# Lifetimes of the second block's gain, gate and statistics buffers in SBUF, and the early gpsimd loads around the last MLP of the first block

A Trainium2 kernel in raw Bass, reviewed for correctness before it was run.

## The reference

~~~python
import jax, jax.numpy as jnp
from jax import lax
import numpy as np
import math
D_MODEL = 1024
BATCH = 1
SEQ = 256
DEPTH = 2
CHUNK = 64
EPS = 1e-6
HEAD_DIM = 64
ATTN_WIDTH = D_MODEL // 2
ATTN_HEADS = ATTN_WIDTH // HEAD_DIM
ROPE_DIM = HEAD_DIM // 4
ROPE_THETA = 500000.0
IDX_HEADS = 4
IDX_DIM = 64
IDX_SCALE = (IDX_DIM ** -0.5) * (IDX_HEADS ** -0.5)
TOPK_MAX = 256
QBLOCK = 64
CONV_WIDTH = D_MODEL // 2
CONV_GROUPS = 8
CONV_K = 3
N_BRANCH = 2
MLP_HIDDEN = 4 * D_MODEL
PROJ_SIZES = (ATTN_WIDTH, ATTN_WIDTH, ATTN_WIDTH, IDX_HEADS * IDX_DIM, IDX_DIM, IDX_HEADS,
              CONV_WIDTH, CONV_WIDTH, CONV_WIDTH, N_BRANCH * D_MODEL)
IN_COLS = sum(PROJ_SIZES)
def rmsnorm(x, g):
    xf = x.astype(jnp.float32)
    y = xf * lax.rsqrt(jnp.mean(xf * xf, axis=-1, keepdims=True) + EPS)
    return (y * g.astype(jnp.float32)).astype(x.dtype)
def rope_tables(T):
    inv = 1.0 / (ROPE_THETA ** (jnp.arange(0, ROPE_DIM, 2, dtype=jnp.float32) / ROPE_DIM))
    ang = jnp.arange(T, dtype=jnp.float32)[:, None] * inv[None, :]
    return jnp.cos(ang), jnp.sin(ang)
def apply_partial_rope(x, cos, sin):
    half = ROPE_DIM // 2
    xr = x[..., :ROPE_DIM].astype(jnp.float32)
    x1, x2 = xr[..., :half], xr[..., half:]
    c = cos[None, :, None, :]
    s = sin[None, :, None, :]
    rot = jnp.concatenate([x1 * c - x2 * s, x2 * c + x1 * s], axis=-1)
    return jnp.concatenate([rot.astype(x.dtype), x[..., ROPE_DIM:]], axis=-1)
def dsa_attention(q, k, v, iq, ik, iw):
    B, T, H, Dh = q.shape
    topk = min(TOPK_MAX, T // 4)
    nblk = T // QBLOCK
    key_pos = jnp.arange(T)
    scale = Dh ** -0.5
    ikf = ik.astype(jnp.float32)
    def block(i):
        t0 = i * QBLOCK
        qb = lax.dynamic_slice_in_dim(q, t0, QBLOCK, axis=1)
        iqb = lax.dynamic_slice_in_dim(iq, t0, QBLOCK, axis=1).astype(jnp.float32)
        iwb = lax.dynamic_slice_in_dim(iw, t0, QBLOCK, axis=1).astype(jnp.float32)
        tpos = t0 + jnp.arange(QBLOCK)
        limit = (tpos // CHUNK + 1) * CHUNK
        admissible = key_pos[None, :] < limit[:, None]
        logits = jnp.einsum('bthd,bsd->bths', iqb, ikf)
        score = jnp.einsum('bths,bth->bts', jax.nn.relu(logits), iwb) * IDX_SCALE
        score = jnp.where(admissible[None], score, -jnp.inf)
        _, idx = lax.top_k(score, topk)
        valid = idx < limit[None, :, None]
        kg = jax.vmap(lambda kk, ii: kk[ii])(k, idx)
        vg = jax.vmap(lambda vv, ii: vv[ii])(v, idx)
        s = jnp.einsum('bthd,btkhd->bthk', qb, kg).astype(jnp.float32) * scale
        s = jnp.where(valid[:, :, None, :], s, -jnp.inf)
        p = jax.nn.softmax(s, axis=-1).astype(v.dtype)
        return jnp.einsum('bthk,btkhd->bthd', p, vg)
    out = lax.map(block, jnp.arange(nblk))
    return out.transpose(1, 0, 2, 3, 4).reshape(B, T, H * Dh)
def short_conv(xc, conv_w):
    T = xc.shape[1]
    xp = jnp.pad(xc, ((0, 0), (CONV_K - 1, 0), (0, 0)))
    out = xp[:, 0:T] * conv_w[0]
    for j in range(1, CONV_K):
        out = out + xp[:, j:j + T] * conv_w[j]
    return out
def first_inputs(seed: int = 0) -> dict:
    key = jax.random.key(seed)
    ks = jax.random.split(key, 12)
    f32 = jnp.float32
    x = jax.random.normal(ks[0], (BATCH, SEQ, D_MODEL), f32)
    norm_mix = 1.0 + 0.02 * jax.random.normal(ks[1], (DEPTH, D_MODEL), f32)
    w_in = jax.random.normal(ks[2], (DEPTH, D_MODEL, IN_COLS), f32) * D_MODEL ** -0.5
    conv_w = jax.random.normal(ks[3], (DEPTH, CONV_K, CONV_WIDTH), f32) * CONV_K ** -0.5
    w_attn_out = jax.random.normal(ks[4], (DEPTH, ATTN_WIDTH, D_MODEL), f32) * ATTN_WIDTH ** -0.5
    w_conv_out = jax.random.normal(ks[5], (DEPTH, CONV_WIDTH, D_MODEL), f32) * CONV_WIDTH ** -0.5
    w_mix_out = jax.random.normal(ks[6], (DEPTH, D_MODEL, D_MODEL), f32) * D_MODEL ** -0.5
    norm_mlp = 1.0 + 0.02 * jax.random.normal(ks[7], (DEPTH, D_MODEL), f32)
    w_mlp_up = jax.random.normal(ks[8], (DEPTH, D_MODEL, MLP_HIDDEN), f32) * D_MODEL ** -0.5
    w_mlp_down = jax.random.normal(ks[9], (DEPTH, MLP_HIDDEN, D_MODEL), f32) * MLP_HIDDEN ** -0.5
    norm_final = 1.0 + 0.02 * jax.random.normal(ks[10], (D_MODEL,), f32)
    return {"x": x, "norm_mix": norm_mix, "w_in": w_in, "conv_w": conv_w,
            "w_attn_out": w_attn_out, "w_conv_out": w_conv_out, "w_mix_out": w_mix_out,
            "norm_mlp": norm_mlp, "w_mlp_up": w_mlp_up, "w_mlp_down": w_mlp_down,
            "norm_final": norm_final}
def first_block(x, norm_mix, w_in, conv_w, w_attn_out, w_conv_out, w_mix_out,
              norm_mlp, w_mlp_up, w_mlp_down, norm_final):
    B, T, D = x.shape
    cos, sin = rope_tables(T)
    offsets = np.cumsum(PROJ_SIZES)[:-1].tolist()
    for l in range(DEPTH):
        u = rmsnorm(x, norm_mix[l])
        proj = u @ w_in[l]
        q, k, v, iq, ik, iw, cB, cC, ch, g = jnp.split(proj, offsets, axis=-1)
        q = apply_partial_rope(q.reshape(B, T, ATTN_HEADS, HEAD_DIM), cos, sin)
        k = apply_partial_rope(k.reshape(B, T, ATTN_HEADS, HEAD_DIM), cos, sin)
        v = v.reshape(B, T, ATTN_HEADS, HEAD_DIM)
        iq = apply_partial_rope(iq.reshape(B, T, IDX_HEADS, IDX_DIM), cos, sin)
        ik = apply_partial_rope(ik[:, :, None, :], cos, sin)[:, :, 0, :]
        y_attn = dsa_attention(q, k, v, iq, ik, iw) @ w_attn_out[l]
        y_conv = (cB * short_conv(cC * ch, conv_w[l])) @ w_conv_out[l]
        gates = jax.nn.sigmoid(g.reshape(B, T, N_BRANCH, D))
        merged = gates[:, :, 0] * y_attn + gates[:, :, 1] * y_conv
        x = x + merged @ w_mix_out[l]
        u = rmsnorm(x, norm_mlp[l])
        x = x + jnp.square(jax.nn.relu(u @ w_mlp_up[l])) @ w_mlp_down[l]
    return rmsnorm(x, norm_final)
DEPTH_2 = 1
N_HEADS_A = 8
N_KV_A = 2
GROUP_A = N_HEADS_A // N_KV_A
N_HEADS_B = 8
WINDOW = 128
WIN_BLOCK = 128
T5_BUCKETS = 32
T5_MAX_DIST = 128
GRID_W = 64
NA_ROWS = 8
NA_COLS = 16
PEER_HEADS = 8
PEER_KEYS = 128
N_EXPERTS = PEER_KEYS * PEER_KEYS
PEER_QDIM = 256
PEER_HALF = PEER_QDIM // 2
PEER_TOPK = 16
PEER_CHUNK = 128
NEG = -1e30
W_QA = N_HEADS_A * HEAD_DIM
W_KVA = N_KV_A * HEAD_DIM
W_B = N_HEADS_B * HEAD_DIM
D_MIX = W_QA + W_B
D_IN = W_QA + 2 * W_KVA + 3 * W_B
IN_SPLITS = [W_QA, W_QA + W_KVA, W_QA + 2 * W_KVA, W_QA + 2 * W_KVA + W_B, W_QA + 2 * W_KVA + 2 * W_B]
def rms_norm(x, g):
    xf = x.astype(jnp.float32)
    y = xf * lax.rsqrt(jnp.mean(xf * xf, axis=-1, keepdims=True) + EPS)
    return (y * g.astype(jnp.float32)).astype(x.dtype)
def modulate(h, shift, scale):
    return h * (1.0 + scale[:, None, :]) + shift[:, None, :]
def t5_bucket(rel):
    half = T5_BUCKETS // 2
    max_exact = half // 2
    ret = jnp.where(rel > 0, half, 0)
    n = jnp.abs(rel)
    nf = jnp.maximum(n, 1).astype(jnp.float32)
    large = max_exact + (jnp.log(nf / max_exact) / math.log(T5_MAX_DIST / max_exact)
                         * (half - max_exact)).astype(jnp.int32)
    large = jnp.minimum(large, half - 1)
    return ret + jnp.where(n < max_exact, n, large)
def windowed_gqa(q, k, v, sink, t5_table):
    B, S = q.shape[0], q.shape[1]
    nb = S // WIN_BLOCK
    span = WIN_BLOCK + 2 * WINDOW
    pad = ((0, 0), (WINDOW, WINDOW), (0, 0), (0, 0))
    k_pad = jnp.pad(k, pad)
    v_pad = jnp.pad(v, pad)
    i = jnp.arange(WIN_BLOCK)[:, None]
    j = jnp.arange(span)[None, :]
    rel = j - WINDOW - i
    band = jnp.abs(rel) <= WINDOW
    bias = t5_table[t5_bucket(rel)].transpose(2, 0, 1).astype(jnp.float32)
    scale = HEAD_DIM ** -0.5
    sink_f = sink.astype(jnp.float32)
    def block(b):
        qb = lax.dynamic_slice_in_dim(q, b * WIN_BLOCK, WIN_BLOCK, axis=1)
        qb = qb.reshape(B, WIN_BLOCK, N_KV_A, GROUP_A, HEAD_DIM)
        kb = lax.dynamic_slice_in_dim(k_pad, b * WIN_BLOCK, span, axis=1)
        vb = lax.dynamic_slice_in_dim(v_pad, b * WIN_BLOCK, span, axis=1)
        s = jnp.einsum('bqgrd,bkgd->bgrqk', qb, kb).astype(jnp.float32)
        s = s.reshape(B, N_HEADS_A, WIN_BLOCK, span) * scale + bias
        kpos = b * WIN_BLOCK - WINDOW + jnp.arange(span)
        valid = band & ((kpos >= 0) & (kpos < S))[None, :]
        s = jnp.where(valid, s, NEG)
        sink_col = jnp.broadcast_to(sink_f[None, :, None, None], (B, N_HEADS_A, WIN_BLOCK, 1))
        p = jax.nn.softmax(jnp.concatenate([s, sink_col], axis=-1), axis=-1)[..., :span]
        p = p.astype(v.dtype).reshape(B, N_KV_A, GROUP_A, WIN_BLOCK, span)
        o = jnp.einsum('bgrqk,bkgd->bqgrd', p, vb)
        return o.reshape(B, WIN_BLOCK, N_HEADS_A * HEAD_DIM)
    out = lax.map(block, jnp.arange(nb))
    return out.transpose(1, 0, 2, 3).reshape(B, S, N_HEADS_A * HEAD_DIM)
def neighbourhood_attention(q, k, v, rpb):
    B, S = q.shape[0], q.shape[1]
    rows = S // GRID_W
    kr = min(NA_ROWS, rows)
    q_g = q.reshape(B, rows, GRID_W, N_HEADS_B, HEAD_DIM)
    k_g = k.reshape(B, rows, GRID_W, N_HEADS_B, HEAD_DIM)
    v_g = v.reshape(B, rows, GRID_W, N_HEADS_B, HEAD_DIM)
    cols = jnp.arange(GRID_W)
    col_start = jnp.clip(cols - NA_COLS // 2, 0, GRID_W - NA_COLS)
    col_idx = col_start[:, None] + jnp.arange(NA_COLS)[None, :]
    col_off = col_idx - cols[:, None] + (NA_COLS - 1)
    scale = HEAD_DIM ** -0.5
    rpb_f = rpb.astype(jnp.float32)
    def row_block(r):
        rs = jnp.clip(r - kr // 2, 0, rows - kr)
        q_r = lax.dynamic_index_in_dim(q_g, r, axis=1, keepdims=False)
        k_band = lax.dynamic_slice_in_dim(k_g, rs, kr, axis=1)
        v_band = lax.dynamic_slice_in_dim(v_g, rs, kr, axis=1)
        k_win = k_band[:, :, col_idx]
        v_win = v_band[:, :, col_idx]
        s = jnp.einsum('bchd,bkcwhd->bhckw', q_r, k_win).astype(jnp.float32) * scale
        row_off = rs + jnp.arange(kr) - r + (NA_ROWS - 1)
        bias = rpb_f[:, row_off[None, :, None], col_off[:, None, :]]
        s = (s + bias[None]).reshape(B, N_HEADS_B, GRID_W, kr * NA_COLS)
        p = jax.nn.softmax(s, axis=-1).reshape(B, N_HEADS_B, GRID_W, kr, NA_COLS).astype(v.dtype)
        return jnp.einsum('bhckw,bkcwhd->bchd', p, v_win)
    out = lax.map(row_block, jnp.arange(rows))
    return out.transpose(1, 0, 2, 3, 4).reshape(B, S, N_HEADS_B * HEAD_DIM)
def peer(h, w_query, sub_keys, u_experts, v_experts):
    B, S, D = h.shape
    tokens = h.reshape(B * S // PEER_CHUNK, PEER_CHUNK, D)
    def chunk(xc):
        qh = (xc @ w_query).reshape(PEER_CHUNK, PEER_HEADS, PEER_QDIM)
        s1 = jnp.einsum('thd,hnd->thn', qh[..., :PEER_HALF], sub_keys[:, 0]).astype(jnp.float32)
        s2 = jnp.einsum('thd,hnd->thn', qh[..., PEER_HALF:], sub_keys[:, 1]).astype(jnp.float32)
        v1, i1 = lax.top_k(s1, PEER_TOPK)
        v2, i2 = lax.top_k(s2, PEER_TOPK)
        cand = (v1[..., :, None] + v2[..., None, :]).reshape(PEER_CHUNK, PEER_HEADS, PEER_TOPK * PEER_TOPK)
        vs, ci = lax.top_k(cand, PEER_TOPK)
        e1 = jnp.take_along_axis(i1, ci // PEER_TOPK, axis=-1)
        e2 = jnp.take_along_axis(i2, ci % PEER_TOPK, axis=-1)
        idx = e1 * PEER_KEYS + e2
        g = jax.nn.softmax(vs, axis=-1)
        u_sel = u_experts[idx]
        v_sel = v_experts[idx]
        z = jnp.einsum('td,thkd->thk', xc, u_sel)
        a = (jax.nn.gelu(z.astype(jnp.float32)) * g).astype(xc.dtype)
        return jnp.einsum('thk,thkd->td', a, v_sel)
    out = lax.map(chunk, tokens)
    return out.reshape(B, S, D)
def second_inputs(seed: int = 0) -> dict:
    key = jax.random.key(seed)
    ks = jax.random.split(key, 20)
    f32 = jnp.float32
    D = D_MODEL
    nrm = lambda k, shape, s: jax.random.normal(k, shape, f32) * s
    return {
        "x": nrm(ks[0], (BATCH, SEQ, D), 1.0),
        "c": nrm(ks[1], (BATCH, D), 1.0),
        "w_ada": nrm(ks[2], (DEPTH_2, D, 6 * D), 0.5 * D ** -0.5),
        "b_ada": nrm(ks[3], (DEPTH_2, 6 * D), 0.02),
        "norm1_g": 1.0 + nrm(ks[4], (DEPTH_2, D), 0.02),
        "w_in": nrm(ks[5], (DEPTH_2, D, D_IN), D ** -0.5),
        "sink_a": nrm(ks[6], (DEPTH_2, N_HEADS_A), 0.5),
        "t5_table": nrm(ks[7], (T5_BUCKETS, N_HEADS_A), 0.3),
        "rpb_b": nrm(ks[8], (DEPTH_2, N_HEADS_B, 2 * NA_ROWS - 1, 2 * NA_COLS - 1), 0.3),
        "out_norm_a": 1.0 + nrm(ks[9], (DEPTH_2, W_QA), 0.02),
        "out_norm_b": 1.0 + nrm(ks[10], (DEPTH_2, W_B), 0.02),
        "w_out": nrm(ks[11], (DEPTH_2, D_MIX, D), D_MIX ** -0.5),
        "norm2_g": 1.0 + nrm(ks[12], (DEPTH_2, D), 0.02),
        "w_query": nrm(ks[13], (DEPTH_2, D, PEER_HEADS * PEER_QDIM), D ** -0.5),
        "sub_keys": nrm(ks[14], (DEPTH_2, PEER_HEADS, 2, PEER_KEYS, PEER_HALF), PEER_HALF ** -0.5),
        "u_experts": nrm(ks[15], (DEPTH_2, N_EXPERTS, D), D ** -0.5),
        "v_experts": nrm(ks[16], (DEPTH_2, N_EXPERTS, D), 1.0),
        "final_g": 1.0 + nrm(ks[17], (D,), 0.02),
    }
def second_block(x, c, w_ada, b_ada, norm1_g, w_in, sink_a, t5_table, rpb_b, out_norm_a, out_norm_b,
              w_out, norm2_g, w_query, sub_keys, u_experts, v_experts, final_g):
    B, S, D = x.shape
    c_act = jax.nn.silu(c)
    for layer in range(DEPTH_2):
        ada = c_act @ w_ada[layer] + b_ada[layer]
        shift1, scale1, gate1, shift2, scale2, gate2 = jnp.split(ada, 6, axis=-1)
        h = modulate(rms_norm(x, norm1_g[layer]), shift1, scale1)
        proj = h @ w_in[layer]
        qa, ka, va, qb, kb, vb = jnp.split(proj, IN_SPLITS, axis=-1)
        o_a = windowed_gqa(qa.reshape(B, S, N_HEADS_A, HEAD_DIM),
                           ka.reshape(B, S, N_KV_A, HEAD_DIM),
                           va.reshape(B, S, N_KV_A, HEAD_DIM),
                           sink_a[layer], t5_table)
        o_b = neighbourhood_attention(qb.reshape(B, S, N_HEADS_B, HEAD_DIM),
                                      kb.reshape(B, S, N_HEADS_B, HEAD_DIM),
                                      vb.reshape(B, S, N_HEADS_B, HEAD_DIM),
                                      rpb_b[layer])
        mixed = jnp.concatenate([rms_norm(o_a, out_norm_a[layer]),
                                 rms_norm(o_b, out_norm_b[layer])], axis=-1)
        x = x + gate1[:, None, :] * (mixed @ w_out[layer])
        h2 = modulate(rms_norm(x, norm2_g[layer]), shift2, scale2)
        x = x + gate2[:, None, :] * peer(h2, w_query[layer], sub_keys[layer],
                                          u_experts[layer], v_experts[layer])
    return rms_norm(x, final_g)
def setup_inputs(seed=0):
    out = dict(first_inputs(seed))
    for name, value in second_inputs(seed + 1).items():
        if name != "x":
            out[name + "_2"] = value
    return out
def reference(
    x, norm_mix, w_in, conv_w, w_attn_out, w_conv_out, w_mix_out, norm_mlp, w_mlp_up,
    w_mlp_down, norm_final, c_2, w_ada_2, b_ada_2, norm1_g_2, w_in_2, sink_a_2, t5_table_2,
    rpb_b_2, out_norm_a_2, out_norm_b_2, w_out_2, norm2_g_2, w_query_2, sub_keys_2, u_experts_2,
    v_experts_2, final_g_2,
):
    x = first_block(
        x, norm_mix, w_in, conv_w, w_attn_out, w_conv_out, w_mix_out, norm_mlp, w_mlp_up,
        w_mlp_down, norm_final,
    )
    return second_block(
        x, c_2, w_ada_2, b_ada_2, norm1_g_2, w_in_2, sink_a_2, t5_table_2, rpb_b_2,
        out_norm_a_2, out_norm_b_2, w_out_2, norm2_g_2, w_query_2, sub_keys_2, u_experts_2,
        v_experts_2, final_g_2,
    )
_drawn_inputs = setup_inputs
def setup_inputs(seed=0):
    import zlib
    import numpy as np
    out = dict(_drawn_inputs(seed))
    spreads = {}
    factors = {'norm1_g_2': 4.387,
     'sink_a_2': 64.0,
     'out_norm_a_2': 58.667,
     'out_norm_b_2': 51.328,
     'final_g_2': 23.235,
     'norm2_g_2': 13.419}
    for name, (base, spread) in spreads.items():
        noise = np.random.default_rng([zlib.crc32(name.encode()), seed]).standard_normal(out[name].shape)
        drawn = base * np.exp(spread * noise) if base else spread * noise
        out[name] = __import__('jax').numpy.asarray(drawn.astype(out[name].dtype))
    for name, factor in factors.items():
        out[name] = (out[name] * factor).astype(out[name].dtype)
    return out
~~~

## The kernel before

This version failed with a data race:

~~~text
RaceCondition: Single-core race (core 0)
WRITE(gate) without proper synchronization with prior op WRITE(gcol) that updates s_gain2 to 16, but this WRITE only waited on s_gain2 >= 0. Both are SDMA packets (numbered per (queue, engine) ring, over the whole run, in the order their producers registered them): prior is packets on SWDGE queue 0 (qPoolDynamic) engines 0,1,2,3,4,5,6,7,8,9,10,11,12,13,14,15 (#53 on engine 0); current is packets on SWDGE queue 0 (qPoolDynamic) engines 0,1,2,3,4,5,6,7,8,9,10,11,12,13,14,15 (#57 on engine 0): same ring (engine 0), but no packet from #53 up to (not including) #57 carries DMB or WB, and a bit on t [cut]
Prior Instruction I-7674 :  PL DMACopy wait:S[s_relu]>=33 out=[dt.float32@gcol_set:[[16, 128], [1, 16]]] in=[dt.float32@gain_cols_set:[[16, 128], [1, 16]]] queue=qPoolDynamic mode=Copy oob_is_err=True cce_op=AluOpType.bypass single_packet=False ant_dge_precooked=False  update:S[s_gain2]+=16
Current Instruction I-7681 :  PL DMACopy wait:S[s_ada]>=22 out=[dt.float32@gate_set+1024:[[4096, 128], [1, 1024]]] in=[dt.float32@w_ada_set+3276800:[[1024, 128], [1, 1024]]] queue=qPoolDynamic mode=Copy oob_is_err=True cce_op=AluOpType.bypass single_packet=False ant_dge_precooked=False  update:S[s_wada1]+=16
~~~

Parts that the change does not touch are left out, as marked.

~~~python
import math
import numpy as np
from contextlib import ExitStack
import concourse.bass as bass
from concourse import mybir
F32 = mybir.dt.float32
F32R = mybir.dt.float32r
U32 = mybir.dt.uint32
ALU = mybir.AluOpType
ACT = mybir.ActivationFunctionType
AX = mybir.AxisListType
ENG = mybir.EngineType
P = 128
T, D = 256, 1024
NT, KD = T // P, D // P
LAYERS = 2
H, DH = 8, 64
W = H * DH
KW = W // P
IH = 4
TOPK = T // 4
CHUNK = 64
TAPS = 3
HID = 4 * D
KH = HID // P
ROPE, ROPE_THETA = DH // 4, 500000.0
EPS = 1e-6
WINDOW, T5_BUCKETS, T5_MAX = 128, 32, 128
GRID_W, NA_ROWS, NA_COLS = 64, 8, 16
ROWS = T // GRID_W
PH, PK, PT = 8, 128, 16
BIAS_W = T + P
T5_W = BIAS_W + P
NA_DR = 2 * ROWS - 1
ROOT_GUESS = float(0x5F3759DF)
BIG = 1e30
OUT_OF_BLOCK = -3.0e38
TAKEN = -3.4e38
PIECE = 1024
RING = 4
AHEAD = 3
N_LAYER = 59 + 2 * KH
ADA_GROUPS = 6
ADA_RING = 4
ADA_PER_LAYER = ADA_GROUPS // LAYERS
N_MIXER2 = 18 + KD
N_QUERY = 2 * PH
N_PIECES = LAYERS * N_LAYER + N_MIXER2 + N_QUERY + 2 * PK
SEL_PIECES = 8
FIRST = PH * SEL_PIECES + RING
# ... lines 51 to 73 left out
def build(nc, stream, x_in, gains2, gain_cols, conv_w, w_ada, b_ada, c_cols, kept_in, rope_in, na_mask_in,
          t5_in, t5_hot, rpb_pad, sinks, sub_keys, gain_out, out):
    ctx = ExitStack()
    with ctx:
        def sb(c, name, shape, dt=F32):
            return c.enter_context(nc.sbuf_tensor(name, shape, dt))
        def sem(name):
            return ctx.enter_context(nc.semaphore(name))
        t5_dram = nc.dram_tensor("t5_by_distance", [1, H * T5_W], F32, kind="Internal").ap()
        t5_rows = nc.dram_tensor("t5_rows", [P, H * T5_W], F32, kind="Internal").ap()
        rpb_rows = nc.dram_tensor("rpb_rows", [GRID_W, H * NA_DR * P], F32, kind="Internal").ap()
        x_dram = nc.dram_tensor("x_parked", [NT, P, D], F32, kind="Internal").ap()
        ada_dram = nc.dram_tensor("ada_rows", [ADA_GROUPS, D], F32, kind="Internal").ap()
# ... lines 87 to 102 left out
        bank = [ctx.enter_context(nc.psum_tensor(f"bank{i}", [P, 512], F32)) for i in range(8)]
# ... lines 104 to 136 left out
        PE = Line(nc.tensor, sem("s_pe"))
        AC = Line(nc.scalar, sem("s_ac"))
        VE = Line(nc.vector, sem("s_ve"))
        lines = (PE, AC, VE)
        compute = bass.OrderedEngineSet([ENG.PE, ENG.Activation, ENG.DVE])
        V, S, M, G = nc.vector, nc.scalar, nc.tensor, nc.gpsimd
# ... lines 143 to 313 left out
                marks[1][0] = add_chunk(x, 1, 0, scale)
                yield
                marks[1][1] = add_chunk(x, 1, 1, scale)
                yield
            splits = held_pieces(count, lhs, acc, steps())
            for k in range(4):
                turn(k, 1)
            for k in range(4, 7):
                turn(k, 0)
            for k in range(4):
                lower(k)
            for k in range(4, 7):
                turn(k, 1)
            turn(7, 0)
            turn(7, 1)
            for k in range(4, KD):
                lower(k)
            for c in splits:
                split(c)
            got_sums[0] = squares(x, space_junk, 5, marks, 1)
            return ready
        def acc_banks():
            for b in range(4):
                take(b)
            return [[bank[0][:, :], bank[1][:, :]], [bank[2][:, :], bank[3][:, :]]]
        SAME_GROUP = [slice(h, h + 2) for h in range(0, H, 2)]
        SAME_PARITY = [slice(h, h + 3, 2) for h in (0, 1, 4, 5)]
        def attention(tt, nk, q, k, v, bias, bias_mark, buf, o, marks, pairs, sink=None):
            p, pt = buf["p"], buf["pt"]
            mx, nm, sm, ri, es = (buf["rows"][:, j, :] for j in range(5))
            for hp in range(H // 2):
                sbank = buf["score_banks"][hp]
                take(sbank)
                PE.wait(*marks)
                for e, h in enumerate(range(H)[pairs[hp]]):
                    i = M.matmul(bank[sbank][:, e * nk:(e + 1) * nk], q(h), k(h), start=True, stop=True,
                                 skip_group_check=True)
                m = PE.done(i)
                m = VE.go((m, *bias_mark, buf.get("p_free")), V.scalar_tensor_tensor,
                          p[:, pairs[hp], 0:nk],
                          bank[sbank][:, 0:2 * nk].rearrange("p (a n) -> p a n", a=2),
                          rm[:, 2, tt:tt + 1], bias(pairs[hp]), ALU.mult, ALU.add)
                free[sbank] = (m,)
                if hp % 2:
                    yield
            if sink is None:
                m = VE.go((m,), V.tensor_reduce, nm, p[:, :, 0:nk], AX.X, ALU.max, negate=True)
            else:
                m = VE.go((m,), V.tensor_reduce, mx, p[:, :, 0:nk], AX.X, ALU.max)
                m = VE.go((m,), V.tensor_tensor, mx, mx, sink, ALU.max)
                m = VE.go((m,), V.tensor_scalar, nm, mx, -1.0, None, ALU.mult)
                m = VE.go((m,), V.tensor_tensor, es, sink, nm, ALU.add)
            yield
            if sink is not None:
                e_m = AC.go((m,), S.activation, es, es, ACT.Exp)
            for h in range(H):
                m1 = AC.go((m,), S.activation, p[:, h, 0:nk], p[:, h, 0:nk], ACT.Exp,
                           bias=nm[:, h:h + 1], accum_out=sm[:, h:h + 1])
                if h % 3 == 2:
                    yield
            if sink is not None:
                m = VE.go((m1, e_m), V.tensor_tensor, sm, sm, es, ALU.add)
                m = VE.go((m,), V.reciprocal, ri, sm)
            else:
                m = VE.go((m1,), V.reciprocal, ri, sm)
            yield
            n = 0
            for kt in range(nk // P):
                for g in range(2):
                    b = buf["turn_banks"][n % 2]
                    t = transposes(b, [p[:, h, kt * P:(kt + 1) * P] for h in range(4 * g, 4 * g + 4)],
                                   (m1,))
                    dst = pt[:, kt, 4 * g:4 * g + 4, :]
                    src = bank[b][:, :].rearrange("p (h n) -> p h n", h=4)
                    if n % 2:
                        e1 = VE.go((t, buf.get("pt_free")), V.tensor_copy, dst, src)
                    else:
                        e1 = AC.go((t, buf.get("pt_free")), S.activation, dst, src, ACT.Copy)
                    free[b] = (e1,)
                    PE_marks = buf.setdefault("pt_marks", {})
                    PE_marks[n] = e1
                    n += 1
                yield
            buf["p_free"] = t
            PE.wait(*buf["pt_marks"].values())
            b = buf["turn_banks"][0]
            take(b)
            for h in range(H):
                for kt in range(nk // P):
                    i = M.matmul(bank[b][:, h * DH:(h + 1) * DH], pt[:, kt, h, :], v(kt, h),
                                 start=kt == 0, stop=kt == nk // P - 1, skip_group_check=True)
            t = PE.done(i)
            buf["pt_free"] = t
            yield
            m = VE.go((t, m), V.tensor_tensor, o.rearrange("p (h d) -> p h d", h=H),
                      bank[b][:, :].rearrange("p (h d) -> p h d", h=H),
                      ri.unsqueeze(2).to_broadcast([P, H, DH]), ALU.mult)
            free[b] = (m,)
            buf["done"] = m
        def weave(main, side, every=1):
            for n, _ in enumerate(main):
                for _ in range(every):
                    next(side, None)
            for _ in side:
                pass
        ph1 = ctx.enter_context(ExitStack())
        x = sb(ph1, "x", [P, NT, D])
        xn = sb(ph1, "xn", [P, NT, D])
        space = sb(ph1, "space", [P, 4, D])
        buf = {"p": space[:, 0:2, :].rearrange("p a (h n) -> p (a h) n", n=T),
               "pt": space[:, 2:4, :].rearrange("p a (h n) -> p a h n", n=P),
               "rows": sb(ph1, "rows", [P, 5, H]), "score_banks": (0, 1, 2, 3), "turn_banks": (6, 7)}
        o_sb = sb(ph1, "o_sb", [P, NT, W])
        qT, kT = sb(ph1, "qT", [P, KW, T]), sb(ph1, "kT", [P, KW, T])
        v_sb = sb(ph1, "v_sb", [P, NT, W])
        ph1a = ph1.enter_context(ExitStack())
        rope = sb(ph1a, "rope", [P, 2, 2 * T])
        turn = sb(ph1a, "turn", [P, 3 * P])
        cw_all = sb(ph1a, "cw_all", [P, LAYERS, KW * TAPS])
        cw = sb(ph1a, "cw", [P, KW, TAPS])
        gate = sb(ph1a, "gate", [P, 2 * KD, T])
        iqT, ikT = sb(ph1a, "iqT", [P, 2, T]), sb(ph1a, "ikT", [P, T])
        iw = sb(ph1a, "iw", [P, NT, IH])
        work = sb(ph1a, "work", [P, 2, T])
        score, sbias = sb(ph1a, "score", [P, NT, T]), sb(ph1a, "sbias", [P, NT, T])
        top8 = sb(ph1a, "top8", [P, 8])
        rot = sb(ph1a, "rot", [P, 2, 2 * T])
        R, R2 = sb(ph1a, "R", [P, T])[:, :], sb(ph1a, "R2", [P, T])[:, :]
        cc = sb(ph1a, "cc", [P, 2, 2 * T])
        prod = sb(ph1a, "prod", [P, KW, T + TAPS - 1])
        yc = sb(ph1a, "yc", [P, KW, T])
        o_hi, o_lo = sb(ph1a, "o_hi", [P, KW, T], F32R), sb(ph1a, "o_lo", [P, KW, T], F32R)
        y_hi, y_lo = sb(ph1a, "y_hi", [P, KW, T], F32R), sb(ph1a, "y_lo", [P, KW, T], F32R)
        relu = qT[:, 0:2, :]
        ada_raw = gate[:, :, :].rearrange("p (s a) n -> p s (a n)", s=ADA_RING)
        ada_acc = space[:, 0:ADA_PER_LAYER, :]
        ada_hi = y_hi[:, :, :].rearrange("p a n -> p (a n)")
        ada_lo = y_lo[:, :, :].rearrange("p a n -> p (a n)")
        ada_row = o_sb[0:1, :, :].rearrange("p a n -> p (a n)")
        c_act = c_tmp[:, 1, :]
        def load_first(s):
            nc.sync.dma_start(raw[:, s, :], stream[s]).then_inc(landed[s], 16)
        nc.sync.dma_start(kept[:, :], kept_in).then_inc(s_kept, 16)
        for tt in range(NT):
            nc.scalar.dma_start(x[:, tt, :], x_in[tt * P:(tt + 1) * P, :]).then_inc(s_x[tt], 16)
        load_first(0)
        nc.sync.wait_ge(s_x[1], 16)
        for s in range(1, RING):
            load_first(s)
        def load_piece(i, s):
            nc.sync.wait_ge(s_split, i * RING + (s + 1 - RING))
            nc.sync.dma_start(raw[:, s, :], stream[bass.ds(i * RING + s, 1), :, :].rearrange(
                "a p n -> (a p) n")).then_inc(landed[s], 16)
        with nc.sync.Fori(1, N_PIECES // RING) as i:
            for s in range(RING):
                load_piece(i, s)
        for s in range(N_PIECES % RING):
            load_piece(N_PIECES // RING, s)
        hot = buf["p"][0:DH, 0:2, :].rearrange("p a n -> p (a n)")
        t5 = buf["p"][0:DH, 2, 0:H]
        t5_row = buf["p"][0:H, 3:5, :].rearrange("p a n -> p (a n)")
        G.wait_ge(s_x[1], 16)
        G.dma_start(hot, t5_hot).then_inc(s_t5, 16)
        G.dma_start(t5, t5_in).then_inc(s_t5, 16)
        G.dma_start(c_col, c_cols).then_inc(s_c, 16)
        G.dma_start(rope[:, :, :].rearrange("p a n -> p (a n)"), rope_in[:, 0:4 * T]).then_inc(s_rope, 16)
        G.dma_start(turn[:, :], rope_in[:, 4 * T:4 * T + 3 * P]).then_inc(s_rope, 16)
        G.dma_start(cw_all[:, :, :], conv_w).then_inc(s_cw, 16)
        nc.vector.memset(prod[:, :, 0:TAPS - 1], 0.0)
        G.wait_ge(s_t5c, 1)
        G.dma_start(t5_dram.rearrange("a (h n) -> (a h) n", h=H), t5_row).then_inc(s_t5w, 16)
        def after_piece(n):
            G.wait_ge(s_used, n)
        G.wait_ge(s_t5w, 16)
        for j in range(8):
            after_piece(20 + 2 * j)
            n = GRID_W // 8
            G.dma_start(rpb_rows[j * n:(j + 1) * n], rpb_pad.partition_broadcast(n).rearrange(
                "p a n -> p (a n)")).then_inc(s_naw, 16)
        for j in range(8):
            after_piece(20 + 2 * (8 + j))
            n = P // 8
            G.dma_start(t5_rows[j * n:(j + 1) * n], t5_dram.partition_broadcast(n).rearrange(
                "p a n -> p (a n)")).then_inc(s_t5r, 16)
        def after_tile(n):
            G.wait_ge(s_relu, n)
        def load_ada(layer, n):
            k = layer * ADA_PER_LAYER * KD + n
            if k >= ADA_RING:
                G.wait_ge(s_ada, k - ADA_RING + 1)
            G.dma_start(ada_raw[:, n % ADA_RING, :], w_ada[k]).then_inc(s_wada[n % ADA_RING], 16)
        def start_ada(layer):
            after_tile(layer * KH + 1)
        def store_ada(g):
            G.wait_ge(s_row, g + 1)
            G.dma_start(ada_dram[g:g + 1, :], ada_row).then_inc(s_stored, 16)
            G.wait_ge(s_stored, 16 * (g + 1))
            G.dma_start(ada_dram[g:g + 1, :], b_ada[g:g + 1, :], accum_op=ALU.add).then_inc(s_biased, 16)
            G.sem_inc(s_free, 1)
        G.sem_inc(s_free, 1)
        start_ada(0)
        for g in range(ADA_PER_LAYER):
            for k in range(KD):
                load_ada(0, g * KD + k)
            if g:
                store_ada(g - 1)
        store_ada(ADA_PER_LAYER - 1)
        x_marks = [[(s_x[tt], 16)] * 2 for tt in range(NT)]
        space_junk = work[:, :, :].rearrange("p a n -> p (a n)")
        ones = VE.go((), V.memset, one[:, :], 1.0)
        ones = VE.go((ones,), V.tensor_copy, one_r[:, :], one[:, :])
        PE.wait(ones)
        keep_clock(4, 20)
        split_hi(0)
        split_lo(0)
        u_ready = []
        for k, b in enumerate((0, 1, 2, 3, 5, 6, 7, 0)):
            if k == KD - 1:
                keep_clock(4, 2)
            i = transposes(b, [x[:, tt, k * P:(k + 1) * P] for tt in range(NT)], (*x_marks[0], *x_marks[1], (s_kept, 16)))
            m1 = AC.go((i, (s_kept, 16)), S.activation, u_hi[:, k, :], bank[b][:, 0:T], ACT.Copy,
                       scale=first_gain[:, k:k + 1])
            m = VE.go((m1, i, (s_kept, 16)), V.scalar_tensor_tensor, u_lo[:, k, :], bank[b][:, 0:T],
                      first_gain[:, k:k + 1], u_hi[:, k, :].bitcast(F32), ALU.mult, ALU.subtract)
            free[b] = (m1, m)
            u_ready.append((m1, m))
        for c in range(1, AHEAD):
            split(c)
        for tt in range(NT):
            got_sums[0] = squares(x, space_junk, 5, x_marks, tt)
        for layer in range(LAYERS):
            U = (u_hi, u_lo)
# ... lines 546 to 837 left out
                gains[:, LAYERS + layer, :], 4)
            take(4), take(5)
            def up(q, tile, first=False, own=None):
                hi, lo = own or (a_hi[:, q, :], a_lo[:, q, :])
                if not first:
                    nc.tensor.wait_ge(s_act, (tile - 2) * 3 + 1)
                m = piece_b([bank[4 + q][:, 0:T]], *U, ready=u_ready if first and q == 0 else None)
                nc.scalar.wait_ge(*m)
                if not first:
                    nc.scalar.wait_ge(s_act, (tile - 2) * 3 + 3)
                nc.scalar.activation(relu[:, q, :], bank[4 + q][:, 0:T], ACT.Relu).then_inc(s_relu, 1)
                nc.vector.wait_ge(s_relu, tile + 1)
                nc.vector.tensor_tensor(relu[:, q, :], relu[:, q, :], bank[4 + q][:, 0:T],
                                        ALU.mult).then_inc(s_act, 1)
                nc.vector.wait_ge(s_act, tile * 3 + 1)
                if not first and own is None:
                    nc.vector.wait_ge(s_used, m[1] + 1)
                nc.vector.tensor_copy(hi, relu[:, q, :]).then_inc(s_act, 1)
                nc.vector.wait_ge(s_act, tile * 3 + 2)
                nc.vector.tensor_tensor(lo, relu[:, q, :], hi.bitcast(F32), ALU.subtract).then_inc(s_act, 1)
            def down(q, tile, first):
                nc.tensor.wait_ge(s_act, tile * 3 + 3)
                s = next_piece()
                for tt in range(NT):
                    for n in range(2):
                        i = mm3(acc[tt][n], a_hi[:, q, tt * P:(tt + 1) * P],
                                a_lo[:, q, tt * P:(tt + 1) * P], w_hi[:, s, n * 512:(n + 1) * 512],
                                w_lo[:, s, n * 512:(n + 1) * 512], first, False)
                return used(i)
            def ada_piece(g, k):
                n = layer * (ADA_PER_LAYER * KD) + g * KD + k
                nc.vector.wait_ge(s_wada[k % ADA_RING],
                                  layer * (16 * ADA_PER_LAYER * KD // ADA_RING)
                                  + g * (16 * KD // ADA_RING) + 16 * (k // ADA_RING + 1))
                total = ada_acc[:, bass.ds(g, 1), :].rearrange("p a n -> p (a n)")
                if k == 0:
                    nc.vector.tensor_scalar(total, ada_raw[:, k % ADA_RING, :], c_act[:, k:k + 1], None,
                                            ALU.mult).then_inc(s_ada, 1)
                else:
                    nc.vector.wait_ge(s_ada, n)
                    nc.vector.scalar_tensor_tensor(total, ada_raw[:, k % ADA_RING, :], c_act[:, k:k + 1], total,
                                                   ALU.mult, ALU.add).then_inc(s_ada, 1)
            def ada_split(g):
                n = layer * ADA_PER_LAYER + g
                total = ada_acc[:, bass.ds(g, 1), :].rearrange("p a n -> p (a n)")
                nc.scalar.wait_ge(s_ada, n * KD + KD)
                nc.scalar.activation(ada_hi, total, ACT.Copy).then_inc(s_ahi, 1)
                nc.vector.wait_ge(s_ahi, n + 1)
                nc.vector.tensor_tensor(ada_lo, total, ada_hi.bitcast(F32), ALU.subtract).then_inc(s_alo, 1)
            def ada_sum(g):
                n = layer * ADA_PER_LAYER + g
                ones = one_r[:, 0:1].to_broadcast([P, P])
                nc.tensor.wait_ge(s_alo, n + 1)
                for half in range(2):
                    cols = slice(half * 512, (half + 1) * 512)
                    M.matmul(bank[6 + half][:, :], ones, ada_hi[:, cols], start=True, stop=False,
                             skip_group_check=True)
                    i = M.matmul(bank[6 + half][:, :], ones, ada_lo[:, cols], start=False, stop=True,
                                 skip_group_check=True)
                i.then_inc(s_asum, 1)
                nc.scalar.wait_ge(s_asum, n + 1)
                nc.scalar.wait_ge(s_free, n + 1)
                for half in range(2):
                    i = nc.scalar.activation(ada_row[:, half * 512:(half + 1) * 512], bank[6 + half][0:1, :],
                                             ACT.Copy)
                i.then_inc(s_row, 1)
            tile0 = layer * KH
            up(0, tile0 + 0, True)
            up(1, tile0 + 1, True)
            m = token_roots(got_sums[0])
            m = VE.go((m,), V.tensor_tensor, rm[:, 3, :], st[:, 3, :], st[:, 3, :], ALU.mult)
            mlp_scale = (rm[:, 3, :], m)
            up(0, tile0 + 2)
            acc = acc_banks()
            down(0, tile0, True)
            up(1, tile0 + 3)
            take(6), take(7)
            down(1, tile0 + 1, False)
            base = at["piece"]
            quads = at["quads"]
            with nc.Fori(0, ADA_PER_LAYER, engines=compute) as g:
                at["quads"], at["piece"] = quads + g * (2 * KD // RING), base
                for k in range(KD):
                    up(k % 2, tile0 + g * KD + (4 + k))
                    for n in {0: (0, 1), 1: (2, 3)}.get(k, (k + 2,) if k < KD - 2 else ()):
                        ada_piece(g, n)
                    down(k % 2, tile0 + g * KD + (2 + k), False)
                    if k == KD - 2:
                        ada_split(g)
                ada_sum(g)
            at["quads"], at["piece"] = quads, base + ADA_PER_LAYER * KD * 2
            for n in range(ADA_PER_LAYER * KD, KH - 6):
                up(n % 2, tile0 + 4 + n)
                down(n % 2, tile0 + 2 + n, False)
            for q in range(2):
                up(q, tile0 + KH - 2 + q, own=(o_hi[:, q, :], o_lo[:, q, :]))
            down(0, tile0 + KH - 4, False)
            if layer < LAYERS - 1:
                down(1, tile0 + KH - 3, False)
            nc.tensor.wait_ge(s_act, (tile0 + KH) * 3)
            for b in (4, 5):
                free[b] = ((s_act, (layer + 1) * KH * 3),)
            for b in (6, 7):
                free[b] = ((s_row, (layer + 1) * ADA_PER_LAYER),)
            last_tiles = [(a_hi, a_lo, 1), (o_hi, o_lo, 0), (o_hi, o_lo, 1)]
            if layer < LAYERS - 1:
                last_tiles.pop(0)
            last_downs = (len(last_tiles), lambda j, tt: [a[:, last_tiles[j][2], tt * P:(tt + 1) * P] for a in last_tiles[j][0:2]],
                          acc)
            nc.scalar.wait_ge(s_free, (layer + 1) * ADA_PER_LAYER + 1)
            if layer < LAYERS - 1:
                u_ready = added_and_turned(*last_downs, x, gains[:, layer + 1, :], 5, mlp_scale)
                assert at["piece"] == (layer + 1) * N_LAYER
        ph1a.close()
        ph1b = ph1.enter_context(ExitStack())
        gains_b = sb(ph1b, "gains_b", [P, 2, D])
        gate1 = sb(ph1b, "gate1", [P, D])
        gcol = sb(ph1b, "gcol", [P, 2, KD])
        acol = sb(ph1b, "acol", [P, 4, KD])
        st2, sst = sb(ph1b, "st2", [P, 6, NT]), sb(ph1b, "sst", [P, 2, 6, NT])
        mx_hi, mx_lo = sb(ph1b, "mx_hi", [P, KD, T], F32R), sb(ph1b, "mx_lo", [P, KD, T], F32R)
        p2 = sb(ph1b, "p2", [P, H, T])
        ob_sb = sb(ph1b, "ob_sb", [P, NT, W])
        bias_a, bias_b = sb(ph1b, "bias_a", [P, H, BIAS_W]), sb(ph1b, "bias_b", [P, H, BIAS_W])
        na_mask = sb(ph1b, "na_mask", [P, GRID_W])
        sink = sb(ph1b, "sink", [P, H])
        rows2 = sb(ph1b, "rows2", [P, 5, H])
        kaT, vaT = sb(ph1b, "kaT", [P, T]), sb(ph1b, "vaT", [P, T])
        va = sb(ph1b, "va", [P, NT, P])
        qbT = sb(ph1b, "qbT", [P, KW, T])
        hT = sb(ph1b, "hT", [P, 4, T])
        og, junk = sb(ph1b, "og", [P, 2, W]), sb(ph1b, "junk", [P, 2, W])
        G.wait_ge(s_naw, 16 * 8)
        G.wait_ge(s_t5r, 16 * 8)
        start_ada(LAYERS - 1)
        G.dma_start(gcol[:, :, :], gain_cols).then_inc(s_gain2, 16)
        row = H * NA_DR * P
        def load_bias_b(half, h):
            G.dma_start(
                bias_b[half * GRID_W:(half + 1) * GRID_W, h, :].rearrange("p (q c) -> p q c", c=GRID_W),
                bass.AP(tensor=rpb_rows.tensor, offset=(h * NA_DR + 1 - half) * P + GRID_W - 1,
                        ap=[[row - 1, GRID_W], [P, BIAS_W // GRID_W], [1, GRID_W]])).then_inc(s_na, 16)
        def load_column(j, g, done):
            G.dma_start(acol[:, j, :], ada_dram[g:g + 1, :].rearrange("a (k p) -> p (a k)", p=P),
                        allow_slow_non_contiguous=True).then_inc(done, 16)
        G.wait_ge(s_biased, 16 * ADA_PER_LAYER)
        for j in range(2):
            load_column(j, j, s_ada1)
        for n in range(ADA_PER_LAYER * KD):
            load_ada(LAYERS - 1, n)
            if n == 6:
                G.dma_start(na_mask[:, :], na_mask_in).then_inc(s_na, 16)
                G.dma_start(sink[:, :], sinks.partition_broadcast(P)).then_inc(s_sink, 16)
            if n >= 8:
                load_bias_b((n - 8) // H, (n - 8) % H)
            if n == KD + 3:
                G.dma_start(bias_a[:, :, :], bass.AP(tensor=t5_rows.tensor, offset=P - 1,
                                                     ap=[[H * T5_W - 1, P], [T5_W, H], [1, BIAS_W]])
                            ).then_inc(s_t5b, 16)
            if n == 2 * KD + 3:
                G.dma_start(gains_b[:, :, :], gains2.partition_broadcast(P)).then_inc(s_gain2, 16)
            if n % KD == 3 and n > KD:
                store_ada((LAYERS - 1) * ADA_PER_LAYER + n // KD - 1)
        store_ada(ADA_GROUPS - 1)
        G.wait_ge(s_biased, 16 * ADA_GROUPS)
        G.dma_start(gate1[:, :], ada_dram[2:3, :].partition_broadcast(P).rearrange(
            "p a n -> p (a n)")).then_inc(s_ada2, 16)
        for j, g in ((2, 3), (3, 4)):
            load_column(j, g, s_ada2)
        ada_norm1, ada_rest = (s_ada1, 16 * 2), (s_ada2, 16 * 3)
        got = {}
        def column_scale(j, side):
            return VE.go((side, (s_gain2, 32)), V.scalar_tensor_tensor, acol[:, 2 * j + 1, :],
                         acol[:, 2 * j + 1, :], 1.0, gcol[:, j, :], ALU.add, ALU.mult)
        diag = space[:, 3, 0:NT * P].rearrange("p (t n) -> p t n", t=NT)
        def diagonals(r):
            for tt in range(NT):
                m = VE.go((r, (s_kept, 16)), V.tensor_scalar, diag[:, tt, :], ident, st[:, 3, tt:tt + 1], None, ALU.mult)
            return m
        def modulated_to_u(src, marks, scaled, j, on_act):
            ready, late, marks_b = [], [], []
            VE.wait(scaled)
            def lower_tile(k, m, m1):
                ready.append((m1, VE.go((m, m1), V.tensor_tensor, u_lo[:, k, :], hT[:, k % 4, :],
                                        u_hi[:, k, :].bitcast(F32), ALU.subtract)))
            PE.wait(*marks)
            turned = []
            for g, b in enumerate((6, 7, 0, 1)):
                take(b)
                for e in range(2):
                    k = 2 * g + e
                    for tt in range(NT):
                        i = M.matmul(bank[b][:, e * T + tt * P:e * T + (tt + 1) * P], src[:, tt, k * P:(k + 1) * P],
                                     diag[:, tt, :], start=True, stop=True, skip_group_check=True)
                    turned.append(PE.done(i))
            for g, b in enumerate((6, 7, 0, 1)):
                i = turned[2 * g + 1]
                for e in range(2):
                    k = 2 * g + e
                    old = ready[k - 4] if k >= 4 else ()
                    if e == on_act:
                        m = AC.go((i, scaled, *old, *marks_b), S.activation, hT[:, k % 4, :],
                                  bank[b][:, e * T:(e + 1) * T],
                                  ACT.Identity, bias=acol[:, 2 * j, k:k + 1], scale=acol[:, 2 * j + 1, k:k + 1])
                    else:
                        m = VE.go((i, *old, *marks_b), V.tensor_scalar, hT[:, k % 4, :],
                                  bank[b][:, e * T:(e + 1) * T], acol[:, 2 * j + 1, k:k + 1],
                                  acol[:, 2 * j, k:k + 1], ALU.mult, ALU.add)
                    m1 = AC.go((m,), S.activation, u_hi[:, k, :], hT[:, k % 4, :], ACT.Copy)
                    marks_b.append(m)
                    late.append((k, m, m1))
                    if len(late) > 1:
                        lower_tile(*late.pop(0))
                free[b] = tuple(marks_b)
                marks_b.clear()
            lower_tile(*late.pop(0))
            return ready
        space_lo = [space[:, 0, 0:512], space[:, 2, 0:512]]
        scaled = column_scale(0, ada_norm1)
        x_marks, g_marks = [[None, None], [None, None]], [[None, None], [None, None]]
        def sum_of(tt, n):
            cols = slice(n * 512, (n + 1) * 512)
            x_marks[tt][n] = add_chunk(x, tt, n, mlp_scale)
            g_marks[tt][n] = VE.go((x_marks[tt][n], (s_gain2, 32)), V.tensor_tensor, xn[:, tt, cols],
                                   x[:, tt, cols], gains_b[:, 0, cols], ALU.mult)
        def sums():
            for tt in range(NT):
                for n in range(2):
                    sum_of(tt, n)
                    square_of(x, 5, x_marks, tt, n)
                    if tt + n < NT:
                        square_of(xn, 7, g_marks, tt, n)
                    yield
        def square_of(src, row, marks, tt, n):
            cols = slice(n * 512, (n + 1) * 512)
# ... lines 1073 to 1082 left out
        m = VE.go((m,), V.tensor_tensor, st[:, 9, :], st[:, 7, :], st[:, 8, :], ALU.add)
        m1 = VE.go((m1,), V.tensor_scalar, st2[:, 1, :], st[:, 0, :], 1.0 / D, EPS, ALU.mult, ALU.add)
        m = VE.go((m,), V.tensor_scalar, st[:, 4, :], st[:, 9, :], 1.0 / D, None, ALU.mult)
        m = VE.go((m, m1), V.scalar_tensor_tensor, st[:, 1, :], st2[:, 1, :], EPS, st[:, 4, :],
                  ALU.mult, ALU.add)
        m, mean_mark = diagonals(root(st, NT, m)), m1
# ... lines 1089 to 1092 left out
        U = (u_hi, u_lo)
        def own_scale(tt, r):
            got["r1", tt] = VE.go((r, *g_marks[tt]), V.scalar_tensor_tensor, x[:, tt, :], x[:, tt, :],
                                  st2[:, 3, tt:tt + 1], gains_b[:, 0, :], ALU.mult, ALU.mult)
        def masked(n):
            c = BIAS_W // GRID_W
# ... lines 1099 to 1104 left out
        def unit(tt, kind, q, k, v, bias, bias_mark, o, ready, order, turn_banks, out_bank, limit=None):
# ... lines 1106 to 1172 left out
            got["squares", kind, tt] = AC.go((m,), S.activation, junk[:, tt, :], o, ACT.Square,
                                             accum_out=sst[:, kind, 0, tt:tt + 1])
            yield
            cols = slice(kind * W, (kind + 1) * W)
            og_m = VE.go((m, got["r", kind, tt], own.get("og_free")), V.scalar_tensor_tensor, og[:, tt, :], o,
                         sst[:, kind, 3, tt:tt + 1], gains_b[:, 1, cols], ALU.mult, ALU.mult)
            yield
            b = out_bank
# ... lines 1181 to 1257 left out
        def branch_scales(kind, tiles):
            marks = [got["squares", kind, tt] for tt in range(NT)[tiles]]
            m = VE.go(marks, V.tensor_scalar, sst[:, kind, 1, tiles], sst[:, kind, 0, tiles], 1.0 / W, EPS,
                      ALU.mult, ALU.add)
            m = root(sst[:, kind, :, tiles], len(marks), m)
            for tt in range(NT)[tiles]:
                got["r", kind, tt] = m
# ... lines 1265 to 1268 left out
        def add_out(tt, n):
            cols = slice(n * 512, (n + 1) * 512)
            b = 2 * tt + n
            m = VE.go((got["out", tt, n], ada_rest, got.get(("hT", n))), V.tensor_tensor, added[:, n, :], bank[b][:, :],
                      gate1[:, cols], ALU.mult)
            free[b] = (m,)
            m = VE.go((m, got["r1", tt]), V.tensor_tensor, x[:, tt, cols], x[:, tt, cols], added[:, n, :], ALU.add)
# ... lines 1276 to 1283 left out
        for n, _ in enumerate(main):
# ... lines 1285 to 1288 left out
            if n == 4:
                r1_mark = root(st2, NT, mean_mark)
            if n in (5, 6):
                own_scale(n - 5, r1_mark)
# ... lines 1293 to 1364 left out
        split_lo(c + KW + 2)
        ph1.close()
        Z = sb(ctx, "Z", [P, PK * T])
        sel = sb(ctx, "sel", [P, 3, T])
        GROUP = 4
# ... lines 1370 to 1419 left out
        CH = Line(nc.vector, s_chain)
# ... lines 1421 to 1733 left out
def kept_table(gains):
    row = np.arange(P, dtype=np.float32)
    return np.concatenate([np.eye(P, dtype=np.float32), np.tile(row, (P, 1)),
                           np.tile(row[:PT], (P, 1)), gains.reshape(2 * LAYERS * KD, P).T], 1)
def rope_table():
# ... lines 1739 to 1751 left out
    twice[0:DH, 0:P] = np.tile(turn[0:DH, 0:DH], (1, 2))
    twice[0:DH, P:2 * P] = np.tile(np.eye(DH, dtype=np.float32), (1, 2))
# ... lines 1754 to 1767 left out
def na_column_mask():
# ... lines 1769 to 1771 left out
    return np.tile(np.where(seen, 0.0, -BIG).astype(np.float32), (2, 1))
def kernel(**inputs):
# ... lines 1774 to 1804 left out
    args = {k: nc.dram_tensor(k, v.shape, F32, kind="ExternalInput").ap() for k, v in arrays.items()}
    out = nc.dram_tensor("out", (T, D), F32, kind="ExternalOutput").ap()
# ... lines 1807 to 1810 left out
~~~

## The change

The second block's gains, modulation columns and biases are fetched on the gpsimd queue while the first block's last MLP is still running. The change gives `gains_b`, `gate1`, `gcol`, `acol`, `st2` and `sst` a place in the outer `ph1` scope, so they no longer share bytes with `gate`, whose space serves as the `ada_raw` ring. The remaining second-block tensors stay in `ph1b` and reuse the space of the first block's scratch once that scratch is dead.

~~~diff
--- before.py
+++ after.py
@@ -425,8 +425,13 @@
                "rows": sb(ph1, "rows", [P, 5, H]), "score_banks": (0, 1, 2, 3), "turn_banks": (6, 7)}
         o_sb = sb(ph1, "o_sb", [P, NT, W])
         qT, kT = sb(ph1, "qT", [P, KW, T]), sb(ph1, "kT", [P, KW, T])
         v_sb = sb(ph1, "v_sb", [P, NT, W])
+        gains_b = sb(ph1, "gains_b", [P, 2, D])
+        gate1 = sb(ph1, "gate1", [P, D])
+        gcol = sb(ph1, "gcol", [P, 2, KD])
+        acol = sb(ph1, "acol", [P, 4, KD])
+        st2, sst = sb(ph1, "st2", [P, 6, NT]), sb(ph1, "sst", [P, 2, 6, NT])
         ph1a = ph1.enter_context(ExitStack())
         rope = sb(ph1a, "rope", [P, 2, 2 * T])
         turn = sb(ph1a, "turn", [P, 3 * P])
         cw_all = sb(ph1a, "cw_all", [P, LAYERS, KW * TAPS])
@@ -949,13 +954,8 @@
                 u_ready = added_and_turned(*last_downs, x, gains[:, layer + 1, :], 5, mlp_scale)
                 assert at["piece"] == (layer + 1) * N_LAYER
         ph1a.close()
         ph1b = ph1.enter_context(ExitStack())
-        gains_b = sb(ph1b, "gains_b", [P, 2, D])
-        gate1 = sb(ph1b, "gate1", [P, D])
-        gcol = sb(ph1b, "gcol", [P, 2, KD])
-        acol = sb(ph1b, "acol", [P, 4, KD])
-        st2, sst = sb(ph1b, "st2", [P, 6, NT]), sb(ph1b, "sst", [P, 2, 6, NT])
         mx_hi, mx_lo = sb(ph1b, "mx_hi", [P, KD, T], F32R), sb(ph1b, "mx_lo", [P, KD, T], F32R)
         p2 = sb(ph1b, "p2", [P, H, T])
         ob_sb = sb(ph1b, "ob_sb", [P, NT, W])
         bias_a, bias_b = sb(ph1b, "bias_a", [P, H, BIAS_W]), sb(ph1b, "bias_b", [P, H, BIAS_W])
~~~

## The check

The check is the build for the chip, then a run in the instruction-level simulator with its race detector on. The run must end, and the outputs must be finite and agree with the reference within bounds. The ways it can end:

A. it passes
B. a data race: two accesses to the same memory (SBUF, PSUM or DRAM) that nothing orders, a PSUM bank conflict among them
C. a semaphore race: a wait that different increments can meet, or an increment or clear that is not ordered with a wait and can change what the wait sees
D. deadlock or hang: instructions wait on each other for ever, whether the build finds the cycle, the simulator stops, or the run times out
E. NaN or inf turns up in an output or on the way
F. wrong values: finite, but they differ from the reference by more than the check allows
G. a read of memory that was never written or still holds another tile's data, or an access out of bounds
H. the build refuses the kernel: no space, an operand or instruction that the hardware rules do not allow, or a check of the builder such as low-precision accumulation
I. the chip stops the program with an error

## The review, before the run

**Layout model.** `ph1b` starts where `ph1a` started. The old race checks this. `gcol` lay 12288 bytes in (`gains_b` 8192 + `gate1` 4096). `gate` starts at 4096 + 1536 + 96 + 48 = 5776, so ring slot 1 covers 9872..13968. That is the reported pair, so offsets can be counted by hand, give or take a little padding.

**The six moved tensors.** They now alias nothing in `ph1a`. The `gcol`, `acol` and `gains_b` DMAs cannot touch `ada_raw`, which closes the old race.

**Space.** The move adds about 12.6 KB to the `ph1a` phase, for roughly 79 KB above the rest of `ph1`. The `ph1b` phase already needed about 86 KB there and is unchanged in total. The peak does not grow, so a refusal for space is unlikely.

**The tensors left in `ph1b`.** They slide down by the same 12.6 KB, and four of them are DMA targets while `ph1a` scratch is live: `na_mask`, `sink`, `bias_a` and `bias_b`. New offsets:
- `mx_hi`, `mx_lo`, `p2`, `ob_sb`: 0..28672
- `bias_a`: 28672..40960
- `bias_b`: 40960..53248
- `na_mask`: 53248..53504, then `sink` to 53536

The `ph1a` side:
- `gate`: 5776..22160
- `work`: 25264..27312
- `score` through `R2`: up to 37584
- `cc`: to 41680, `prod`: to 45808, `yc`: to 49904
- `o_hi`: 49904..54000, `o_lo`: to 58096
- `y_hi`, `y_lo`: 58096..66288

**Overlaps that look safe.**
- `bias_a` covers only attention and convolution scratch. That is finished before `start_ada(LAYERS - 1)` passes `s_relu >= 33`.
- `na_mask` and `sink` lie in `o_hi[:, 3, :]`, which the shown MLP code does not write.
- `ada_hi` and `ada_lo` (`y_hi`, `y_lo`) now lie under `qbT`, `hT` and `og`, which no early DMA fills.
- The `ada_raw` ring lies under `mx_hi`, `mx_lo` and `p2`, which are written by compute later.

**The least trusted place: `bias_b` over `o_hi`.** The MLP's last two tiles run `up(q, tile0 + KH - 2 + q, own=(o_hi[:, q, :], o_lo[:, q, :]))`. DVE therefore writes `o_hi[:, 0:2, :]`, bytes 49904..51952. Each head of `bias_b` takes 1536 bytes:
- head 5: 48640..50176
- head 6: 50176..51712
- head 7: 51712..53248

The two `o_hi` rows cover the end of head 5, all of head 6 and 240 bytes of head 7.

`load_bias_b((n - 8) // H, (n - 8) % H)` writes those heads at n = 13, 14, 15 and 21, 22, 23, during the ada loop. The `o_hi` writes come after that loop. Before them DVE waits on `s_relu`, `s_act`, `s_wada`, `s_ada` and `s_ahi`, never on `s_na`, which those DMAs raise.

Completion of a later `s_wada` load might be credited with ordering earlier descriptors. Even so, the last `load_bias_b(1, 7)` is issued after `load_ada` n = 23, so no load DVE waits for follows it. `own` also skips the `s_used` wait. This is an unordered write against write on the same SBUF bytes.

With lucky timing the result is still bad. The tile's activations replace finished bias values, and the PE reads `o_hi` in the last down-projections from bytes a DMA could overwrite.

**Semaphore counts.** `s_gain2` gets 16 + 16 against the wait for 32. `s_ada1` gets 32 and `s_ada2` gets 48, both waited in full. Each `s_wada` slot has one load in flight, gated by `k - ADA_RING + 1` on `s_ada`. `store_ada` orders store and accumulate through `s_stored`. No count changed, so nothing new can hang.

**Numerics.** No arithmetic is touched. `st2` and `sst` are only relocated.

Chances: A 5%, B 84%, C 2%, D 1%, E 1%, F 4%, G 1%, H 1%, I 1%.

Forecast: B.

## The result

The version failed with a data race.

~~~text
RaceCondition: Single-core race (core 0)
WRITE(o_hi) without proper synchronization with prior op WRITE(bias_b) that updates s_na to 272, but this WRITE only waited on s_na >= 256. The prior op is SDMA packets on SWDGE queue 0 (qPoolDynamic) engines 0,1,2,3,4,5,6,7,8,9,10,11,12,13,14,15 (#103 on engine 0).
Prior Instruction I-7755 :  PL DMACopy out=[dt.float32@bias_b_set+199296:[[3072, 64], [64, 6], [1, 64]]] in=[dt.float32@rpb_rows_set+6335:[[7167, 64], [128, 6], [1, 64]]] queue=qPoolDynamic mode=Copy oob_is_err=True cce_op=AluOpType.bypass single_packet=False ant_dge_precooked=False  update:S[s_na]+=16
Current Instruction I-7647 : DVE TensorCopy wait:S[s_act]>=190 out=[dt.float32r@o_hi_set+256:[[1024, 128], [1, 256]]] in=[dt.float32@qT_set+256:[[1024, 128], [1, 256]]]  update:S[s_act]++1
~~~

## The repair

A later version passed the same check. Against the failing version:

~~~diff
--- before.py
+++ after.py
@@ -951,22 +951,22 @@
                           acc)
             nc.scalar.wait_ge(s_free, (layer + 1) * ADA_PER_LAYER + 1)
             if layer < LAYERS - 1:
                 u_ready = added_and_turned(*last_downs, x, gains[:, layer + 1, :], 5, mlp_scale)
                 assert at["piece"] == (layer + 1) * N_LAYER
         ph1a.close()
         ph1b = ph1.enter_context(ExitStack())
         mx_hi, mx_lo = sb(ph1b, "mx_hi", [P, KD, T], F32R), sb(ph1b, "mx_lo", [P, KD, T], F32R)
         p2 = sb(ph1b, "p2", [P, H, T])
-        ob_sb = sb(ph1b, "ob_sb", [P, NT, W])
         bias_a, bias_b = sb(ph1b, "bias_a", [P, H, BIAS_W]), sb(ph1b, "bias_b", [P, H, BIAS_W])
         na_mask = sb(ph1b, "na_mask", [P, GRID_W])
         sink = sb(ph1b, "sink", [P, H])
+        ob_sb = sb(ph1b, "ob_sb", [P, NT, W])
         rows2 = sb(ph1b, "rows2", [P, 5, H])
         kaT, vaT = sb(ph1b, "kaT", [P, T]), sb(ph1b, "vaT", [P, T])
         va = sb(ph1b, "va", [P, NT, P])
         qbT = sb(ph1b, "qbT", [P, KW, T])
         hT = sb(ph1b, "hT", [P, 4, T])
         og, junk = sb(ph1b, "og", [P, 2, W]), sb(ph1b, "junk", [P, 2, W])
         G.wait_ge(s_naw, 16 * 8)
         G.wait_ge(s_t5r, 16 * 8)
         start_ada(LAYERS - 1)
~~~

## Which parts matter

Each of these was run through the same check:

- only the part of the repair at lines 964 to 964 (from `rows2 = sb(ph1b, "rows2", [P, 5, H])`) of the failing version: was refused by the build ("ValueError: Tensor name 'ob_sb' already used (TensorDebugInfo(tensor_name='ob_sb', format='NHC', shape=VecI64([128, 2, 512]))) /   line 1808, in kernel: build(nc, out=out, **args) /   line 964, in build: ob_sb = sb(ph1b, "ob_sb", [P, NT, W])")

## Why

**The fault.** `ph1b` opens where `ph1a` opened, so its tensors take the bytes of the closed phase. Python closes `ph1a` before `bias_b` is allocated. The engines do not stop there: the gpsimd queue issues the `bias_b` loads while the last MLP still writes `ph1a` tensors. The fault is that `bias_b` then covers rows of `o_hi` that this MLP has yet to write.

**The bytes.** These are sums of tensor sizes per partition, counted from the common start. In `ph1a`, everything before `o_hi` adds up to 49904, so `o_hi[:, 0, :]` is 49904..50928 and `o_hi[:, 1, :]` is 50928..51952. In `ph1b`, `mx_hi`, `mx_lo`, `p2` and `ob_sb` take 28672 and `bias_a` takes 12288, so `bias_b` is 40960..53248. At 1536 bytes per head, head 5 is 48640..50176, head 6 is 50176..51712 and head 7 is 51712..53248.

The change moved six tensors, 12624 bytes in all, out of `ph1b`. That cured the `gcol` race and slid `bias_b` down onto these rows.

**The message.** The prior op writes `bias_b_set+199296`, which is 64 × 3072 + 7 × 384: partition 64, head 7. That is `load_bias_b(1, 7)`, issued at n = 23. `s_na` has by then received one increment from `na_mask` and sixteen from the bias loads, 17 × 16 = 272.

The current op writes `o_hi_set+256`, which is row 1, and waits for `s_act` >= 190 = 63 × 3 + 1. Tile 63 is 32 + 32 − 2 + 1, the q = 1 trip of `up(q, tile0 + KH - 2 + q, own=(o_hi[:, q, :], o_lo[:, q, :]))` in the second layer. Row 1 and head 7 share 51712..51952.

No DVE wait shown names `s_na`. The credited 256 is the count after `load_bias_b(1, 6)`. That fits DVE waiting on `s_wada` for `load_ada` n = 23, which is queued behind that load. `load_bias_b(1, 7)` follows `load_ada` n = 23, and no gpsimd load that DVE is shown to wait for before the `o_hi` write is queued after it. Row 0 touches only heads 5 and 6, so row 1 is the first to meet the uncredited load.

**The repair.** It is one move: `ob_sb` goes from before `bias_a` to after `sink`. The four early DMA targets drop by 4096 bytes. `bias_a` becomes 24576..36864, `bias_b` 36864..49152, `na_mask` 49152..49408 and `sink` ends at 49440. `bias_b` now ends 752 bytes below `o_hi`, and `bias_a` still starts above `gate`, which ends at 22160. `ob_sb` takes 49440..53536, over `o_hi`, and no early DMA shown targets it.

This is a cure. With the biases loaded this early, the activations and the biases are alive at the same time, so they need different bytes. A DVE wait on `s_na` before the `own` writes would order the pair, yet the activations would still erase loaded biases in heads 5 to 7 (not run).

**Parts.** The run with only the added line was refused because the name `ob_sb` was used twice. It says nothing about the race. The deletion and the addition are the two halves of one move; the deletion alone was not run.

**Not settled.** No address is printed, so the offsets rest on sizes and on the absence of much padding; both reported pairs agree with them. How the checker arrived at 256 is inferred. By the same sums, the version before the change had `bias_b` at 53584, over rows of `o_lo` and over `ada_hi` and `ada_lo`; its run stopped at `gcol` first, so this was not run.

## On a chip

Yes, it would do harm: if the DMA lands between the DVE write and the matmuls that read `o_hi`, the final down-projection multiplies bias values in place of activations, and if DVE writes last, loaded biases in `bias_b` are destroyed. A landing after those matmuls would spare that one load, but the biases loaded earlier into heads 5 and 6 are overwritten all the same. This rests on the two writers and their overlapping bytes in the code, and on the Trainium skill's page "DMA: Bandwidth & Descriptors", by which a DMA's data is known to have landed once its completion semaphore has received the full increment; no DVE wait shown before the `o_hi` write covers `load_bias_b(1, 7)`.

## The review in hindsight

The review forecast B and named the pair that the tool reported. The deciding step was laying both phases out in bytes from their common start, after testing that model against the old `gcol` race. It then asked which early DMA targets fall on scratch that is still written. "head 7: 51712..53248" against row 1 of `o_hi` gave the reported collision.

The second good step was granting that a later `s_wada` load may order earlier descriptors, and then noting that `load_bias_b(1, 7)` "is issued after `load_ada` n = 23". That is the load in the message, and it fits the credited 256.

The remark "With lucky timing the result is still bad" is right, and the code bears it out. Heads 5 and 6 are loaded before the `o_hi` writes by the very ordering that the review grants, so their overwritten parts are lost whatever the timing of the last load.

## What to carry to other kernels

When two allocation phases share space, closing the first in Python does not end its use on the engines. For every DMA that fills a second-phase tensor early, compute its byte range and compare it with each first-phase tensor that is still to be read or written. Moving a tensor out of a shared phase slides all the tensors behind it, so redo the whole overlap table and not only the pair that was reported. If both contents must live at once, move the bytes apart, since a wait would only order the damage.
